# A change to a kernel

A Trainium2 kernel in raw Bass. Each change is traced through the code before it is run; then its result is given, and at the end why.

## The inputs

From the reference program:

~~~python
D_MODEL = 1024
BATCH = 1
SEQ = 512
DEPTH = 2
GRID_W = 64
CTX_LEN = 256
ROPE_THETA = 10000.0
RMS_EPS = 1e-6
GLA_HEADS = 4
GLA_DK = 64
GLA_DV = 128
GLA_RANK = 16
GLA_TAU = 16.0
GLA_CHUNK = 64
SWA_HEADS = 8
SWA_KV_HEADS = 2
SWA_HD = 64
WINDOW = 128
SWA_BLOCK = WINDOW
MLA_HEADS = 8
MLA_Q_RANK = 512
MLA_KV_RANK = 256
MLA_NOPE = 128
MLA_ROPE = 64
MLA_V = 128
MLA_BLOCK = 128
MLA_SCALE = (MLA_NOPE + MLA_ROPE) ** -0.5
N_EXPERTS = 64
TOP_K = 8
N_GROUPS = 8
TOPK_GROUPS = 4
D_EXPERT = 256
D_SHARED = 256
ROUTED_SCALE = 2.5
MOE_BLOCK = 128
EVEN_SPLITS = (GLA_HEADS * GLA_DK, GLA_HEADS * GLA_DK, GLA_HEADS * GLA_DV, GLA_HEADS * GLA_DV, GLA_RANK, GLA_RANK, SWA_HEADS * SWA_HD, SWA_KV_HEADS * SWA_HD, SWA_KV_HEADS * SWA_HD)
EVEN_IN = sum(EVEN_SPLITS)
EVEN_OUT = GLA_HEADS * GLA_DV + SWA_HEADS * SWA_HD
ODD_SPLITS = (MLA_Q_RANK, MLA_KV_RANK, MLA_ROPE)
ODD_IN = sum(ODD_SPLITS)
ODD_OUT = MLA_HEADS * MLA_V
N_EVEN = (DEPTH + 1) // 2
N_ODD = DEPTH // 2
~~~

The reference program's inputs, by name, type and shape:

~~~text
x: float32 [1, 512, 1024]
c: float32 [1, 1024]
ctx: float32 [1, 256, 1024]
c_ctx: float32 [1024]
w_mod: float32 [2, 1024, 6144]
b_mod: float32 [2, 6144]
g_mix_pre: float32 [2, 1024]
g_mix_post: float32 [2, 1024]
g_ffn_pre: float32 [2, 1024]
g_ffn_post: float32 [2, 1024]
w_in_e: float32 [1, 1024, 2336]
gla_wa2: float32 [1, 2, 16, 256]
gla_ba: float32 [1, 2, 256]
gla_norm: float32 [1, 128]
swa_sink: float32 [1, 8]
w_out_e: float32 [1, 1024, 1024]
w_in_o: float32 [1, 1024, 832]
mla_q_norm: float32 [1, 512]
mla_kv_norm: float32 [1, 256]
w_uq: float32 [1, 512, 1536]
w_ukv: float32 [1, 256, 2048]
w_out_o: float32 [1, 1024, 1024]
w_router: float32 [2, 1024, 64]
b_router: float32 [2, 64]
w_exp_gate: float32 [2, 64, 1024, 256]
w_exp_up: float32 [2, 64, 1024, 256]
w_exp_down: float32 [2, 64, 256, 1024]
w_sh_gate: float32 [2, 1024, 256]
w_sh_up: float32 [2, 1024, 256]
w_sh_down: float32 [2, 256, 1024]
~~~

## The kernel

This version passes the check below. Parts that the changes do not touch are left out, as marked.

~~~python
from contextlib import ExitStack
import numpy as np
import concourse.bass as bass
from concourse import mybir
F32 = mybir.dt.float32
I32 = mybir.dt.int32
ALU = mybir.AluOpType
ACT = mybir.ActivationFunctionType
AX = mybir.AxisListType.X
P = 128
D = 1024
KD = D // P
NCTX, NLAT = 256, 512
T = NCTX + NLAT
NT = T // P
CT = NCTX // P
DEPTH = 2
EPS = 1e-6
GH, GDK, GDV, GRANK, GTAU = 4, 64, 128, 16, 16.0
SH, SKV, SHD, WIN = 8, 2, 64, 128
MH, MQR, MKR, MN, MR, MV = 8, 512, 256, 128, 64, 128
# ... lines 22 to 97 left out
def load_mod_columns(sp, tr, layer, js, m, bcol, gcol, loaded):
    dr = tr.dram
    for s in range(2):
        for i, j in enumerate(js):
            if layer and s and j >= 2:
                continue
            sp.dma_start(m[:, s, i, :], tr.mod_raw[layer, s, j * D:(j + 1) * D].rearrange("(p k) -> p k", k=KD)) \
                .then_inc(loaded, 16)
    sp.dma_start(bcol[:], dr["b_mod"][layer, js[0] * D:(js[-1] + 1) * D].rearrange("(j p k) -> p j k", j=len(js), k=KD)) \
        .then_inc(loaded, 16)
    for i, n in enumerate(("g_mix_pre", "g_mix_post", "g_ffn_pre", "g_ffn_post")):
        sp.dma_start(gcol[:, i, :], dr[n][layer].rearrange("(p k) -> p k", k=KD)).then_inc(loaded, 16)
def start(tr):
    nc, dr = tr.nc, tr.dram
    halves, top = (slice(0, KD // 2), slice(KD // 2, KD)), (slice(0, 2), slice(SUB, SUB + 2))
    with Phase(nc) as ph:
# ... lines 114 to 121 left out
        squared, rooted = ph.sem("squared"), ph.sem("rooted")
        c_loaded, w_loaded = ph.sem("c_loaded"), [[ph.sem(f"w_loaded{i}{j}") for j in range(2)] for i in range(2)]
        silu_done, mod_done, rows_done = ph.sem("silu_done"), ph.sem("mod_done"), ph.sem("rows_done")
        turns_done, loaded, biased, ident_loaded = ph.sem("turns_done"), ph.sem("columns_loaded"), ph.sem("biased"), ph.sem("ident_loaded")
        with ph.block() as block:
            @block.sync
            def _(sp):
                sp.dma_start(c2[:, 0, :], dr["c"].rearrange("o (p k) -> (o p) k", k=KD)).then_inc(c_loaded, 16)
                sp.dma_start(c2[:, 1, :], dr["c_ctx"].rearrange("(p k) -> p k", k=KD)).then_inc(c_loaded, 16)
                w_dram = dr["w_mod"][0].rearrange("(p k) n -> p k n", k=KD)
                for i in range(2):
                    for j in range(2):
                        sp.dma_start(w[i][:, halves[j], :], w_dram[:, halves[j], i * D:(i + 1) * D]).then_inc(w_loaded[i][j], 16)
                for t in range(NT):
                    src = dr["ctx"][0, t * P:(t + 1) * P, :] if t < CT else dr["x"][0, (t - CT) * P:(t - CT + 1) * P, :]
                    sp.dma_start(tr.h[:, t, :], src).then_inc(h_loaded[t], 16)
            @block.scalar
            def _(act):
                act.dma_start(tr.ident[:], dr["c_ident"]).then_inc(ident_loaded, 16)
                act.dma_start(bcol[:], dr["b_mod"][0, 0:2 * D].rearrange("(j p k) -> p j k", j=2, k=KD)).then_inc(loaded, 16)
                act.dma_start(gcol[:, 0, :], dr["g_mix_pre"][0].rearrange("(p k) -> p k", k=KD)).then_inc(loaded, 16)
                act.wait_ge(c_loaded, 32)
                nc.scalar.activation(tr.silu_c[:].rearrange("p k s -> p s k"), c2[:], ACT.Silu).then_inc(silu_done, 1)
                for t in range(NT):
                    act.wait_ge(h_loaded[t], 16)
                    if t:
                        act.wait_ge(squared, t)
                    nc.scalar.activation(sq[:], tr.h[:, t, :], ACT.Square, accum_out=tr.h_ss[:, t:t + 1]) \
                        .then_inc(squared, 1)
                act.wait_ge(squared, NT)
                act.wait_ge(filled, 1)
                nc.scalar.activation(rt[:], tr.h_ss[:], ACT.Sqrt, bias=tr.eps[:, 0:1], scale=1.0 / D).then_inc(rooted, 1)
# ... lines 154 to 175 left out
            def _(dve):
                nc.vector.memset(tr.eps[:], EPS).then_inc(filled, 1)
                nc.vector.memset(tr.ones[:], 1.0)
                nc.vector.memset(tr.slot_row[:, :, MAXBLK:MAXBLK + 8], QUADS * T)
                nc.vector.memset(tr.blocks[:], 0)
                for i in range(2):
                    dve.wait_ge(mod_done, i + 1)
                    for b in range(2):
                        nc.vector.tensor_copy(rows[top[b], i, :], acc[i][b][top[b], :]).then_inc(rows_done, 1)
                dve.wait_ge(loaded, 32)
                dve.wait_ge(turns_done, 2)
                pre_columns(dve, tr, 0, m, bcol, gcol, biased, turned[:].rearrange("p j k s -> p s j k"))
                dve.wait_ge(rooted, 1)
                nc.vector.reciprocal(tr.h_rs[:], rt[:])
def pre_columns(dve, tr, layer, m, bcol, gcol, biased, raw=None):
# ... lines 191 to 199 left out
class ModulationEnd:
    def __init__(self, tr, ph):
        self.tr, self.nc = tr, tr.nc
# ... lines 203 to 206 left out
        self.loaded = [ph.sem(f"mod_loaded{i}") for i in range(DEPTH)]
        self.biased, self.pre_biased = ph.sem("mod_biased"), ph.sem("mod_pre_biased")
        self.rows_done, self.stored = ph.sem("mod_rows_done"), ph.sem("mod_rows_stored")
    def sync(self, sp):
        load_mod_columns(sp, self.tr, 0, (2, 3, 4, 5), self.m[0], self.bcol[0], self.gcol[0], self.loaded[0])
        load_mod_columns(sp, self.tr, 1, (0, 1, 2, 3, 4, 5), self.m[1], self.bcol[1], self.gcol[1], self.loaded[1])
# ... lines 213 to 221 left out
    def vector(self, dve):
        n = 0
        for layer in range(DEPTH):
            at = 2 * layer
            dve.wait_ge(self.loaded[layer], 16 * 13)
# ... lines 227 to 241 left out
def norm_transpose(tr, layer, uT, load_ahead):
    nc = tr.nc
    with Phase(nc) as ph:
        xn = [ph.sb(f"xn{i}", [P, D]) for i in range(2)]
        pt = [ph.ps(f"pt{i}", [P, 4, P]) for i in range(4)]
        scaled, turned, placed = ph.sem("scaled"), ph.sem("turned"), ph.sem("placed")
        placed_v = ph.sem("placed_v")
        with ph.block() as block:
            @block.sync
            def _(sp):
                load_ahead(sp)
            @block.scalar
            def _(act):
                for t in range(NT):
                    s = 1 if t < CT else 0
                    act.wait_ge(turned, 2 * t + 2)
                    for k in range(4, 8):
                        nc.scalar.activation(uT[:, k, t * P:(t + 1) * P], pt[(2 * t + 1) % 4][:, k - 4, :],
                                             ACT.Identity, bias=tr.pre_shift[:, layer, k, s:s + 1],
                                             scale=tr.pre_scale[:, layer, k, s:s + 1]).then_inc(placed, 1)
            @block.vector
            def _(dve):
                def scale(t):
                    if t >= 2:
                        dve.wait_ge(turned, 2 * (t - 1))
                    nc.vector.tensor_scalar(xn[t % 2][:], tr.h[:, t, :], tr.h_rs[:, t:t + 1], None, ALU.mult) \
                        .then_inc(scaled, 1)
                scale(0)
                for t in range(NT):
                    if t + 1 < NT:
                        scale(t + 1)
                    s = 1 if t < CT else 0
                    dve.wait_ge(turned, 2 * t + 1)
                    for k in range(4):
                        nc.vector.tensor_scalar(uT[:, k, t * P:(t + 1) * P], pt[(2 * t) % 4][:, k, :],
                                                tr.pre_scale[:, layer, k, s:s + 1], tr.pre_shift[:, layer, k, s:s + 1],
                                                ALU.mult, ALU.add).then_inc(placed_v, 1)
            @block.tensor
            def _(pe):
                for t in range(NT):
                    pe.wait_ge(scaled, t + 1)
                    for half in range(2):
                        if t >= 2:
                            pe.wait_ge(placed if half else placed_v, 4 * (t - 1))
                        for k in range(4):
                            mm = nc.tensor.transpose(pt[(2 * t + half) % 4][:, k, :],
                                                     xn[t % 2][:, half * 4 + k:D:KD], tr.ident[:])
                        mm.then_inc(turned, 1)
# ... lines 290 to 329 left out
        bank = [ph.ps(f"bank{i}", [P, 512]) for i in range(NB)]
# ... lines 331 to 355 left out
            def _(sp):
                for m, (i, s) in enumerate(items):
                    layer, n = slices[i]
                    sp.wait_ge(copied, m + 1)
                    sp.dma_start(tr.mod_raw[layer, s:s + 1, n * MC:(n + 1) * MC],
                                 rows[m % 2 * SUB:m % 2 * SUB + 1, m // 2 % ROWS, :]).then_inc(stored[m // 2 % ROWS], 16)
                for q in range(ROWS):
                    sp.wait_ge(stored[q], 16 * sum(m // 2 % ROWS == q for m in range(len(items))))
            @block.gpsimd
            def _(pool):
                for i, (layer, n) in enumerate(slices):
                    if i >= MBUF:
                        pool.wait_ge(part_done, last_item[i - MBUF])
                    pool.dma_start(wm[i % MBUF], dr["w_mod"][layer].rearrange("(p k) n -> p k n", k=KD)
                                   [:, :, n * MC:(n + 1) * MC]).then_inc(wm_loaded[i % MBUF], 16)
# ... lines 371 to 453 left out
ORDER = [list(range(NT)), list(range(CT))[::-1] + list(range(CT, NT))[::-1]]
# ... lines 455 to 467 left out
            def _(sp):
                load_ahead(sp)
            @block.gpsimd
            def _(pool):
                for i in range(2):
                    other = slice((1 - i) * GDK, (2 - i) * GDK)
                    nc.gpsimd.memset(qb[other, :, :, i, :], 0.0)
                    nc.gpsimd.memset(sm[other, :, :, i, :], 0.0)
# ... lines 476 to 496 left out
            def _(act):
                for n, c in enumerate(chunks):
                    act.wait_ge(turned, n + 1)
                    nc.scalar.copy(kbt[:, c, :, :], turn[n % 2][:]).then_inc(placed, 1)
                for s in range(NT - 1):
                    for d in range(2):
                        act.wait_ge(state, 2 * s + d + 1)
                        for i in range(2):
                            r = slice(i * GDK, (i + 1) * GDK)
                            m = nc.scalar.copy(sm[r, ORDER[d][s + 1], 2 * d:2 * d + 2, i, :], states[r, s % 2, d])
                        m.then_inc(spread, 1)
# ... lines 508 to 528 left out
def gla_outputs(tr, spare, qa, qb, kb, v, sm, gs, cat):
    nc, dr = tr.nc, tr.dram
    with Phase(nc) as ph:
# ... lines 532 to 537 left out
        ss, rt, rs = ph.sb("ss", [P, NT, GH]), ph.sb("rt", [P, NT, GH]), ph.sb("rs", [P, NT, GH])
        sc = [[ph.ps(f"sc{i}{d}", [P, GH, P]) for d in range(2)] for i in range(2)]
        op = [[ph.ps(f"o{i}{j}", [P, GH, GDV]) for j in range(2)] for i in range(2)]
        loaded, scored, masked = ph.sem("loaded"), ph.sem("scored"), ph.sem("masked")
        joined, state_done, out_added = ph.sem("joined"), ph.sem("state_done"), ph.sem("out_added")
        out_done, out_read, squared = ph.sem("out_done"), ph.sem("out_read"), ph.sem("squared")
# ... lines 544 to 546 left out
        with ph.block() as block:
            @block.sync
            def _(sp):
                sp.dma_start(mask[:], dr["c_causal"]).then_inc(loaded, 16)
                sp.dma_start(norm[:], dr["gla_norm"].to_broadcast([P, GDV])).then_inc(loaded, 16)
                modulation.sync(sp)
# ... lines 553 to 588 left out
            def _(dve):
                dve.wait_ge(loaded, 32)
# ... lines 591 to 600 left out
                def finish(c):
                    o = cat[:, c, 0:GH * GDV]
                    dve.wait_ge(rooted, c + 1)
                    nc.vector.reciprocal(rs[:, c, :], rt[:, c, :]).then_inc(inverted, 1)
                    dve.wait_ge(inverted, c + 1)
                    by_head = o.rearrange("p (h e) -> p h e", h=GH)
                    nc.vector.tensor_tensor(by_head, by_head, rs[:, c, :].unsqueeze(2).to_broadcast([P, GH, GDV]), ALU.mult) \
# ... lines 608 to 625 left out
            def _(act):
                def square(c):
                    act.wait_ge(out_added, c + 1)
                    if c:
                        act.wait_ge(squared, c)
                    for head in range(GH):
                        mm = nc.scalar.activation(sq[:, head, :], cat[:, c, head * GDV:(head + 1) * GDV], ACT.Square,
                                                  accum_out=ss[:, c, head:head + 1])
                    mm.then_inc(squared, 1)
                    act.wait_ge(squared, c + 1)
                    nc.scalar.activation(rt[:, c, :], ss[:, c, :], ACT.Sqrt, bias=tr.eps[:, 0:1], scale=1.0 / GDV).then_inc(rooted, 1)
                for c in range(NT):
                    act.wait_ge(state_done, c + 1)
                    nc.scalar.copy(cat[:, c, 0:GH * GDV].rearrange("p (h e) -> p h e", h=GH), op[c % 2][0][:]) \
                        .then_inc(out_read, 1)
                    if c:
                        square(c - 1)
                square(NT - 1)
            @block.gpsimd
            def _(pool):
                pool.wait_ge(loaded, 32)
                for c in range(NT):
                    g = gs[:, c, :].rearrange("p (h e) -> p h e", h=GH)
                    nc.gpsimd.tensor_tensor(g, g, norm[:].unsqueeze(1).to_broadcast([P, GH, GDV]), ALU.mult) \
                        .then_inc(gated, 1)
def local_attention(tr, sqT, skT, sv, cat, qkT, aT, qa, kb, carry):
# ... lines 652 to 656 left out
    def keys(t):
        if t < CT:
            return list(range(CT)), 0
        near = [j for j in (t - 1, t, t + 1) if CT <= j < NT]
        return list(range(CT)) + near, (1 if t == CT else 0)
    with Phase(nc) as ph:
        s = [ph.sb(f"s{i}", [P, SH, NK]) for i in range(2)]
        pT = ph.sb("pT", [P, CT + 3, SH, P])
# ... lines 665 to 676 left out
        reset = pT[:, CT + 2].rearrange("p h n -> p (h n)")[:, 0:T]
# ... lines 678 to 689 left out
        loaded, scored, masked = ph.sem("loaded"), ph.sem("scored"), ph.sem("masked")
# ... lines 691 to 703 left out
        with ph.block() as block:
            @block.sync
            def _(sp):
                sp.dma_start(mask[:], dr["c_band"]).then_inc(loaded, 16)
                sp.dma_start(sink[:], dr["swa_sink"].to_broadcast([P, SH])).then_inc(loaded, 16)
                sp.dma_start(swap[:], dr["c_swap"]).then_inc(rope_loaded, 16)
                sp.dma_start(rope, dr["c_rope"]).then_inc(rope_loaded, 16)
                sp.wait_ge(cleared, 1)
                for d in range(2):
                    sp.dma_start(wa[d * GRANK:(d + 1) * GRANK, d, :], dr["gla_wa2"][0, d]).then_inc(wa_loaded, 16)
                    sp.dma_start(ba[:, 2 * d:2 * d + 2], dr["gla_ba"][0, d].rearrange("(j p) -> p j", p=P),
                                 allow_slow_non_contiguous=True) \
                        .then_inc(wa_loaded, 16)
            @block.gpsimd
            def _(pool):
                pool.wait_ge(rope_loaded, 32)
                for n, x in enumerate(rotating):
                    pool.wait_ge(swapped, n + 1)
                    nc.gpsimd.tensor_tensor(x, x, rope[:, 0, :], ALU.mult).then_inc(cosines, 1)
                for x in range(4):
                    pool.wait_ge(factor_k, x + 1)
                    nc.gpsimd.tensor_tensor(kb[:, x, :], kb[:, x, :], qkT[:, 2 + x % 2, :], ALU.mult)
            @block.tensor
            def _(pe):
                def score(t, head):
                    near = keys(t)[0][CT:]
# ... lines 730 to 735 left out
                    if t == CT and head == 0:
# ... lines 737 to 809 left out
            def _(dve):
# ... lines 811 to 814 left out
                dve.wait_ge(loaded, 32)
# ... lines 816 to 870 left out
                def decays_between(t, i):
                    if 1 <= t < CT + 1 and i in (2, 5):
# ... lines 873 to 1032 left out
def router_weights(tr):
    return tr.slot_row[:, :, 0:2 * NE].bitcast(F32)
def mix_out(tr, layer, cat, vT, tiles, w, w_loaded, router_loaded):
    nc = tr.nc
    n_t = len(tiles)
    kinds = [0, 1] if tiles[0] < CT else [0]
    with Phase(nc) as ph:
        ph.adopt([w_loaded])
        mb = ph.sb("mod_b", [P, 3, len(kinds), D])
        cT = [ph.sb(f"cT{i}", [P, KD, P]) for i in range(2)]
        tmp = [ph.sb(f"tmp{i}", [P, D]) for i in range(2)]
        row = [ph.sb(f"row{i}", [P, D]) for i in range(2)]
        sq = ph.sb("sq", [P, D])
        ss, rt, rs = ph.sb("ss", [P, 2, n_t]), ph.sb("rt", [P, 2, n_t]), ph.sb("rs", [P, 2, n_t])
        cb = [ph.ps(f"cb{i}", [P, 4, P]) for i in range(2)]
        yb = [ph.ps(f"yb{i}", [P, D]) for i in range(2)]
        vb = [ph.ps(f"vb{i}", [P, 4, P]) for i in range(2)]
        loaded = ph.sem("vectors_loaded")
        cat_turned, cat_v, cat_a = ph.sem("cat_turned"), ph.sem("cat_placed_v"), ph.sem("cat_placed_a")
        y_done, squared, rooted, inverted = ph.sem("y_done"), ph.sem("squared"), ph.sem("rooted"), ph.sem("inverted")
        y_scaled, h_done, scaled, row_done = ph.sem("y_scaled"), ph.sem("h_done"), ph.sem("scaled"), ph.sem("row_done")
        row_stored = [ph.sem(f"row_stored{i}") for i in range(2)]
        v_turned, v_v, v_a = ph.sem("v_turned"), ph.sem("v_placed_v"), ph.sem("v_placed_a")
        with ph.block() as block:
            @block.sync
            def _(sp):
                sp.dma_start(router_weights(tr), tr.dram["w_router"][layer].rearrange("(p q k) e -> p q (k e)", q=QUADS, k=2)) \
                    .then_inc(router_loaded, 16)
                for i in range(3):
                    for s in kinds:
                        sp.dma_start(mb[:, i, s, :], mod_vector(tr, layer, i, s)).then_inc(loaded, 16)
                for n, t in enumerate(tiles):
                    sp.wait_ge(row_done, n + 1)
                    sp.dma_start(tr.rows_x[t * P:(t + 1) * P, :], row[n % 2][:]).then_inc(row_stored[n % 2], 16)
                sp.wait_ge(row_stored[0], 16 * ((n_t + 1) // 2))
                sp.wait_ge(row_stored[1], 16 * (n_t // 2))
            @block.tensor
            def _(pe):
                def turn_cat(n):
                    for half in range(2):
                        if n:
                            pe.wait_ge(cat_a if half else cat_v, n)
                        for k in range(4):
                            mm = nc.tensor.transpose(cb[half][:, k, :], cat[:, tiles[n], half * 4 + k:D:KD], tr.ident[:])
                        mm.then_inc(cat_turned, 1)
                def turn_v(n):
                    pe.wait_ge(row_done, n + 1)
                    for half in range(2):
                        if n:
                            pe.wait_ge(v_a if half else v_v, n)
                        for k in range(4):
                            mm = nc.tensor.transpose(vb[half][:, k, :], row[n % 2][:, half * 4 + k:D:KD], tr.ident[:])
                        mm.then_inc(v_turned, 1)
                turn_cat(0)
                pe.wait_ge(w_loaded, 16)
                for n in range(n_t):
                    if n + 1 < n_t:
                        turn_cat(n + 1)
                    pe.wait_ge(cat_v, n + 1)
                    pe.wait_ge(cat_a, n + 1)
                    if n >= 2:
                        pe.wait_ge(y_scaled, n - 1)
                    for half in range(2):
                        for k in range(KD):
                            mm = nc.tensor.matmul(yb[n % 2][:, half * 512:(half + 1) * 512], cT[n % 2][:, k, :],
                                                  w[:, k, half * 512:(half + 1) * 512],
                                                  start=(k == 0), stop=(k == KD - 1))
                    mm.then_inc(y_done, 1)
                    if n:
                        turn_v(n - 1)
                turn_v(n_t - 1)
            @block.scalar
            def _(act):
                def place_cat(n):
                    act.wait_ge(cat_turned, 2 * n + 2)
                    if n >= 2:
                        act.wait_ge(y_done, n - 1)
                    nc.scalar.copy(cT[n % 2][:, 4:8, :], cb[1][:]).then_inc(cat_a, 1)
                def root(n, which, src):
                    if 2 * n + which:
                        act.wait_ge(squared, 2 * n + which)
                    nc.scalar.activation(sq[:], src, ACT.Square, accum_out=ss[:, which, n:n + 1]).then_inc(squared, 1)
                    act.wait_ge(squared, 2 * n + which + 1)
                    nc.scalar.activation(rt[:, which, n:n + 1], ss[:, which, n:n + 1], ACT.Sqrt,
                                         bias=tr.eps[:, 0:1], scale=1.0 / D).then_inc(rooted, 1)
                def place_v(n):
                    act.wait_ge(v_turned, 2 * n + 2)
                    nc.scalar.copy(vT[:, tiles[n], 4:8, :], vb[1][:]).then_inc(v_a, 1)
                place_cat(0)
                for n, t in enumerate(tiles):
                    if n + 1 < n_t:
                        place_cat(n + 1)
                    act.wait_ge(y_done, n + 1)
                    root(n, 0, yb[n % 2][:])
                    act.wait_ge(h_done, n + 1)
                    root(n, 1, tr.h[:, t, :])
                    if n:
                        place_v(n - 1)
                place_v(n_t - 1)
            @block.vector
            def _(dve):
                def place_cat(n):
                    dve.wait_ge(cat_turned, 2 * n + 1)
                    if n >= 2:
                        dve.wait_ge(y_done, n - 1)
                    nc.vector.tensor_copy(cT[n % 2][:, 0:4, :], cb[0][:]).then_inc(cat_v, 1)
                def place_v(n):
                    dve.wait_ge(v_turned, 2 * n + 1)
                    nc.vector.tensor_copy(vT[:, tiles[n], 0:4, :], vb[0][:]).then_inc(v_v, 1)
                def invert(n, which):
                    dve.wait_ge(rooted, 2 * n + which + 1)
                    nc.vector.reciprocal(rs[:, which, n:n + 1], rt[:, which, n:n + 1]).then_inc(inverted, 1)
                    dve.wait_ge(inverted, 2 * n + which + 1)
                place_cat(0)
                dve.wait_ge(loaded, 16 * 3 * len(kinds))
                for n, t in enumerate(tiles):
                    s = 1 if t < CT else 0
# ... lines 1150 to 1178 stand in the diff
PAIRS_AT, LAST_AT, LAST_BUT_ONE_AT, STORED_AT, STEADY_AT, OVER_AT = (2 * NE + i for i in range(6))
EARLY_AT = P
def tile_major(cat):
    return cat[:].rearrange("p t (k c) -> p t k c", k=KD)
PRELOADED = 3
def carve(flat, *sizes):
    at, parts = 0, []
    for n in sizes:
        parts.append(flat[:, at:at + n])
        at += n
    return parts
def route(tr, layer, vT, picks, tiles, ring, xg, s_hT, s_sg, gu_landed, down_landed, router_loaded):
    nc, dr = tr.nc, tr.dram
    n_t = len(tiles)
    HALF, HOTS, SHARED, SCRATCH = n_t // 2, 2, 4, 3
    order = load_order(layer)
    with Phase(nc) as ph:
        sel, m8, lT = carve(ring[:, SCRATCH, :], n_t * NE, n_t * NG * 8, HALF * P)
        wr, sel = router_weights(tr), sel.rearrange("p (n e) -> p n e", e=NE)
        m8, lT = m8.rearrange("p (n g x) -> p n g x", g=NG, x=8), lT.rearrange("p (n t) -> p n t", t=P)
        _, in_block, in_row, repeat, iota = carve(ring[:, 0, :], n_t * (2 * NE + TOPK), HOTS * TOPK * MAXBLK,
                                                  HOTS * TOPK * P, QUADS * P, P)
        repeat = repeat.rearrange("p (q n) -> p q n", q=QUADS)
        in_block = in_block.rearrange("p (h k n) -> p h k n", h=HOTS, k=TOPK)
        in_row = in_row.rearrange("p (h k n) -> p h k n", h=HOTS, k=TOPK)
        bias = ph.sb("bias", [P, NE])
        before, name = ph.sb("before", [P, P]), ph.sb("name", [P, NT, TOPK])
        sorting = ph.sb("sorting", [P, 9, NE])
        rank_at, wide_of, ready, limit, steady, is_filler, home = (sorting[:, x, :] for x in range(7))
        own, favour = sorting[:, 7, 0:1], sorting[:, 8, :]
        quad, row_of = ph.sb("quad", [P, 1]), ph.sb("row_of", [P, 1])
        A, B = [P, n_t, NE], [P, TOPK, MAXBLK]
        dest, d8, weight = picks
        score = ph.sb("score", A)
        chosen = ph.sb("chosen", [P, n_t + 1, NE])
        grp, grp2, top4 = ph.sb("grp", [P, n_t, 12]), ph.sb("grp2", [P, n_t, 12]), ph.sb("top4", [P, n_t, 8])
        g8, pen, top = ph.sb("g8", [P, n_t, 8]), ph.sb("pen", [P, n_t, NG]), ph.sb("top", [P, n_t, 8])
        wsum, wrec = ph.sb("wsum", [P, n_t]), ph.sb("wrec", [P, n_t])
        E = [P, NE]
        count, lanes_i = ph.sb("count", E, I32), ph.sb("lanes_i", E, I32)
        lanes, order_key, base, one64 = (ph.sb(x, E) for x in ("lanes", "order_key", "base", "one64"))
        junk = [ph.sb(f"junk{i}", E) for i in range(4)]
        col = {x: ph.sb(x, [P, 1]) for x in ("key_col", "lanes_col", "larger", "code_col", "late", "fits", "held",
                                             "lane_home", "fillers_in", "lane_word", "free_col")}
        places, codes = ph.sb("places", [P, 2, NE]), ph.sb("codes", E)
        ordered = ph.sb("ordered", [P, 2, NE])
        thirds, alone_i = ph.sb("thirds", E, I32), ph.sb("alone_i", E, I32)
        rest, ends, turns, lags, lane_ends, lane_starts, lane_n, turn_ends, begun, kinds, last_use, over, mine, lane_over, lane_mine = \
            (ph.sb(x, E) for x in ("rest", "ends", "turns", "lags", "lane_ends", "lane_starts", "lane_n", "turn_ends", "begun",
                                   "kinds", "last_use", "over", "mine", "lane_over", "lane_mine"))
        cols = ph.sb("cols", [P, 3])
        latest, newest, halves = ph.sb("latest", [P, 3]), ph.sb("newest", [1, 1]), ph.sb("halves", [1, 2], I32)
        total = ph.sb("total", [REST + 1, 2])
        total_i = ph.sb("total_i", [REST + 1, 2], I32)
        K8 = [P, n_t, TOPK]
        code, rank_i, kind_i, lag_i, step_i, inner_i, lane_i, third_i, slot, block_i, row_i = \
            (ph.sb(x, K8, I32) for x in ("code", "rank_i", "kind_i", "lag_i", "step_i", "inner_i", "lane_i", "third_i",
                                         "slot", "block_i", "row_i"))
        limit8, flex, lead, cut, near, apart8, at_block, at_row = \
            (ph.sb(x, K8) for x in ("limit8", "flex", "lead", "cut", "near", "apart8", "at_block", "at_row"))
# ... lines 1239 to 1252 left out
        loaded, tabled = ph.sem("bias_loaded"), ph.sem("tables_loaded")
# ... lines 1254 to 1262 left out
        with ph.block() as block:
            @block.sync
            def _(sp):
                sp.dma_start(bias[:], dr["b_router"][layer:layer + 1].to_broadcast([P, NE])).then_inc(loaded, 16)
# ... lines 1267 to 1284 left out
            def _(pe):
                pe.wait_ge(router_loaded, 16)
                for k in range(KD):
                    for hf in range(2):
                        lo = tiles[0] + hf * HALF
# ... lines 1290 to 1292 left out
                def shared_part(first, count):
                    for x in range(first, first + count):
# ... lines 1295 to 1301 left out
                        mm = shared_product(nc, s_gu[g % 3], ring, vT, tiles, parts[g], breadth, k)
# ... lines 1303 to 1344 left out
            def _(act):
                for i, x in enumerate(("w_sh_gate", "w_sh_up")):
                    d = ring[:, 4, 0:2 * KD * DE].rearrange("p (i k n) -> p i k n", i=2, k=KD)[:, i]
                    act.dma_start(d, dr[x][layer].rearrange("(p k) n -> p k n", k=KD)).then_inc(s_loaded, 16)
                act.wait_ge(logits, 1)
                nc.scalar.activation(score[:].rearrange("p (s n) e -> p s (n e)", s=2), lg[:, :, 0:HALF * NE],
                                     ACT.Sigmoid).then_inc(scored, 1)
                for g in range(here):
                    m, cols = g // 2, slice(0, breadth * P)
                    act.wait_ge(s_done, g + 1)
                    if m >= 2:
                        act.wait_ge(s_made, m - 1)
                    if g % 2 == 0:
                        nc.scalar.activation(s_sg[m % 2][:, cols], s_gu[g % 3][:, cols], ACT.Silu).then_inc(s_read, 1)
                    else:
                        nc.scalar.copy(s_up[m % 2][:, cols], s_gu[g % 3][:, cols]).then_inc(s_read, 1)
            @block.gpsimd
            def _(pool):
                for q in range(2):
                    nc.gpsimd.memset(xg[q][:], 0.0)
                for m in range(here // 2):
                    h, f, _ = parts[2 * m]
                    pool.wait_ge(s_read, 2 * m + 2)
                    nc.gpsimd.tensor_tensor(s_hT[:, f, h * breadth:(h + 1) * breadth, :].rearrange("p n t -> p (n t)"),
                                            s_sg[m % 2][:, 0:breadth * P], s_up[m % 2][:, 0:breadth * P], ALU.mult).then_inc(s_made, 1)
            @block.vector
            def _(dve):
# ... lines 1372 to 1382 left out
                dve.wait_ge(loaded, 16)
# ... lines 1384 to 1454 left out
                nc.vector.tensor_scalar(kinds[:], steady, -3.0, fits, ALU.add, ALU.mult)
# ... lines 1456 to 1458 left out
                link(nc.vector.scalar_tensor_tensor(kinds[:], junk[0][:], 4.0, kinds[:], ALU.mult, ALU.add))
                link(nc.vector.tensor_scalar(kinds[:], kinds[:], 3.0, None, ALU.add))
                link(nc.vector.scalar_tensor_tensor(junk[1][:], rank_at, col["larger"][:, 0:1], kinds[:],
# ... lines 1462 to 1544 left out
                for n, t in enumerate(tiles):
# ... lines 1546 to 1567 left out
def experts(tr, layer, cat, ring, xg, picks, tiles, s_hT, s_sg, gu_landed, down_landed):
# ... lines 1569 to 1571 left out
    n_t = len(tiles)
# ... lines 1573 to 1577 left out
    kinds = [0, 1] if tiles[0] < CT else [0]
# ... lines 1579 to 1584 left out
    with Phase(nc) as ph:
# ... lines 1586 to 1596 left out
        yb = [y4[:, i, :] for i in range(2)]
        ph.adopt(gu_landed + down_landed)
        y_done, shared_landed = ph.sem("y_done"), ph.sem("shared_landed")
# ... lines 1600 to 1614 left out
        ss, rt, rs = ph.sb("ss", [P, n_t]), ph.sb("rt", [P, n_t]), ph.sb("rs", [P, n_t])
# ... lines 1616 to 1620 left out
        added, squared, rooted = ph.sem("added"), ph.sem("squared"), ph.sem("rooted")
        h_squared, h_rooted = ph.sem("h_squared"), ph.sem("h_rooted")
        inverted, scaled, h_done, out_stored = ph.sem("inverted"), ph.sem("scaled"), ph.sem("h_done"), ph.sem("out_stored")
# ... lines 1624 to 1626 left out
        def table(eng, at, low, high, row=REST):
            return eng.value_load(tr.blocks[row:row + 1, at:at + 1], min_val=low, max_val=high)
# ... lines 1629 to 1644 left out
        with ph.block() as block:
            @block.sync
            def _(sp):
                def entry(row, at, low, high):
                    return sp.value_load(tr.blocks[row:row + 1, bass.ds(at, 1)], min_val=low, max_val=high)
# ... lines 1650 to 1654 left out
                def begin_down(kind, x, e, freed):
                    slot = x % S1 if kind == "steady" else S1 + x % S2
                    place = homes[x % S1] if kind == "steady" else filler_homes[x % S2]
                    if freed is not None:
                        sp.wait_ge(y_done, freed)
# ... lines 1660 to 1685 left out
                with sp.If(steady_steps > STEADY[layer]):
                    with sp.Fori(0, -(-(MOST[layer] - STEADY[layer]) // S1)) as o:
                        with sp.If(o * S1 + STEADY[layer] < steady_steps):
                            for j in range(S1):
                                g = o * S1 + (STEADY[layer] + j)
                                slot = (STEADY[layer] + j) % S1
                                with sp.If(g < steady_steps):
# ... lines 1693 to 1696 left out
                                    sp.wait_ge(y_done, freed)
# ... lines 1698 to 1702 left out
                sp.wait_ge(y_done, over)
                sp.wait_ge(y_done, freed[0])
# ... lines 1705 to 1708 left out
                for j, (n, k) in enumerate(seq):
                    if j in GOT_FROM[1:]:
                        sp.wait_ge(y_done, freed[GOT_FROM.index(j)])
# ... lines 1712 to 1718 left out
                    sp.dma_start(got[j % BUFS], y[tiles[n], :, TOPK - 1 - k, :]).then_inc(fetched[j % BUFS], 16)
                if last:
                    for n, t in enumerate(tiles):
                        sp.wait_ge(h_done, n + 1)
                        sp.dma_start(tr.out[0, (t - CT) * P:(t - CT + 1) * P, :], tr.h[:, t, :]).then_inc(out_stored, 16)
                    sp.wait_ge(out_stored, 16 * n_t)
            @block.gpsimd
            def _(pool):
# ... lines 1727 to 1770 left out
                for s in kinds:
                    pool.dma_start(post[:, s, :], mod_vector(tr, layer, 3, s)).then_inc(post_loaded, 16)
            @block.tensor
            def _(pe):
# ... lines 1775 to 1799 left out
                def down(q, g, s, turn, word, read=True):
# ... lines 1801 to 1807 left out
                    for half in range(2):
                        cols = slice(half * 512, (half + 1) * 512)
                        for k in range(2):
                            for j, rows in enumerate(lane):
                                mm = nc.tensor.matmul(yb[half][rows, :], hT[q][:, k, rows], (mine if j else other)[:, k, cols],
                                                      start=(k == 0), stop=(k == 1))
                    mm.then_inc(y_done, 1)
# ... lines 1815 to 1830 left out
                for x, g in enumerate(left):
                    for k in range(KD):
                        mm = shared_product(nc, s_gu[x], ring, vT, tiles, parts[g], breadth, k)
# ... lines 1834 to 1884 left out
            def _(act):
# ... lines 1886 to 1888 left out
                def read_y(q, g, n16):
                    act.wait_ge(y_done, g + 1)
                    if n16 is not None:
                        act.wait_ge(stored[q], n16)
                    nc.scalar.copy(ys[q][:, 512:D], yb[1]).then_inc(y_a, 1)
# ... lines 1894 to 1914 left out
                def place_y(n):
                    act.wait_ge(taken, by_pe.index(seq.index((n, for_pe[n][-1]))) + 1)
                    nc.scalar.copy(cat[:, tiles[n], :].rearrange("p (i n) -> p i n", i=2),
                                   y_of[n % 2]).then_inc(s_y_placed, 1)
                def root(n):
                    act.wait_ge(shared_added, n + 1)
                    if n:
                        act.wait_ge(squared, n)
                    nc.scalar.activation(sq, f[n % HELD], ACT.Square, accum_out=ss[:, n:n + 1]).then_inc(squared, 1)
                    act.wait_ge(squared, n + 1)
                    nc.scalar.activation(rt[:, n:n + 1], ss[:, n:n + 1], ACT.Sqrt, bias=tr.eps[:, 0:1],
                                         scale=1.0 / D).then_inc(rooted, 1)
                def square_h(n):
                    act.wait_ge(h_done, n + 1)
                    if n:
                        act.wait_ge(h_squared, n)
                    nc.scalar.activation(h_sq, tr.h[:, tiles[n], :], ACT.Square,
                                         accum_out=tr.h_ss[:, tiles[n]:tiles[n] + 1]).then_inc(h_squared, 1)
# ... lines 1933 to 1950 left out
            def _(dve):
# ... lines 1952 to 1964 left out
                def read_y(q, g, n16):
                    dve.wait_ge(y_done, g + 1)
                    if n16 is not None:
                        dve.wait_ge(stored[q], n16)
                    nc.vector.tensor_copy(ys[q][:, 0:512], yb[0]).then_inc(y_v, 1)
# ... lines 1970 to 1985 left out
                third = (len(tiles) + 2) // 3
# ... lines 1987 to 1999 left out
                pick_weights(range(2 * third, len(tiles)))
# ... lines 2001 to 2012 left out
                def finish(n):
                    t = tiles[n]
                    if n == 0:
                        dve.wait_ge(post_loaded, 16 * len(kinds))
                    dve.wait_ge(rooted, n + 1)
                    nc.vector.reciprocal(rs[:, n:n + 1], rt[:, n:n + 1]).then_inc(inverted, 1)
                    dve.wait_ge(inverted, n + 1)
                    if n >= 2:
                        dve.wait_ge(h_done, n - 1)
                    nc.vector.scalar_tensor_tensor(fs[n % 2], f[n % HELD], rs[:, n:n + 1],
                                                   post[:, 1 if t < CT else 0, :], ALU.mult, ALU.mult) \
                        .then_inc(scaled, 1)
                    dve.wait_ge(scaled, n + 1)
                    nc.vector.tensor_tensor(tr.h[:, t, :], tr.h[:, t, :], fs[n % 2], ALU.add).then_inc(h_done, 1)
                for d, j in enumerate(by_dve):
# ... lines 2028 to 2030 left out
                    if k == 1:
                        if n >= HELD:
                            dve.wait_ge(scaled, n - HELD + 1)
# ... lines 2034 to 2039 left out
                    if k == TOPK - 1 and n % 2:
                        for i in (n - 1, n):
# ... lines 2042 to 2044 left out
                            nc.vector.tensor_tensor(fi, fi, cat[:, tiles[i], :], ALU.add).then_inc(shared_added, 1)
# ... lines 2046 to 2061 left out
def feed_forward(tr, layer, cat, tiles, router_loaded):
    n_t = len(tiles)
    with ExitStack() as st:
# ... lines 2065 to 2072 left out
        route(tr, layer, tile_major(cat), picks, tiles, ring, xg, s_hT, s_sg, gu_landed, down_landed, router_loaded)
        experts(tr, layer, cat, ring, xg, picks, tiles, s_hT, s_sg, gu_landed, down_landed)
# ... lines 2075 to 2078 left out
def shared_product(nc, out, ring, vT, tiles, part, breadth, k):
    h, f, i = part
    w = ring[:, 4, 0:2 * KD * DE].rearrange("p (i k n) -> p i k n", i=2, k=KD)
    lo = tiles[0] + h * breadth
    return nc.tensor.matmul(out[:, 0:breadth * P].rearrange("p (n t) -> p n t", t=P), w[:, i, k, f:DE:2],
                            vT[:, lo:lo + breadth, k, :], start=(k == 0), stop=(k == KD - 1))
def load_w_in_o(eng, tr, w, loaded):
    w_dram = tr.dram["w_in_o"][0].rearrange("(p k) n -> p k n", k=KD)
    eng.dma_start(w[:, :, ODD_IN:KR2], w_dram[:, :, ODD_IN - MR:ODD_IN]).then_inc(loaded, 16)
    eng.dma_start(w[:, :, 0:ODD_IN], w_dram).then_inc(loaded, 16)
def load_w_uq(eng, tr, wn, wr, loaded):
    uq = tr.dram["w_uq"][0].rearrange("(p k) (h n) -> k p h n", k=MQR // P, h=MH)
    for k in range(MQR // P):
        eng.dma_start(wn[:, k], uq[k][:, :, 0:MN]).then_inc(loaded, 16)
        eng.dma_start(wr[:, k], uq[k][:, :, MN:MN + MR]).then_inc(loaded, 16)
def odd_project(tr, uT, cqT, ckvT, krT, w, w_loaded, load_ahead):
# ... lines 2095 to 2097 left out
    with Phase(nc) as ph:
# ... lines 2099 to 2101 left out
        ss, rt, rs = ph.sb("ss", [P, NT, 2]), ph.sb("rt", [P, NT, 2]), ph.sb("rs", [P, NT, 2])
        row = [ph.sb(f"row{i}", [P, MQR + MKR]) for i in range(2)]
# ... lines 2104 to 2107 left out
        loaded, rope_done, down_done = ph.sem("loaded"), ph.sem("rope_done"), ph.sem("down_done")
        squared, rooted, inverted = ph.sem("squared"), ph.sem("rooted"), ph.sem("inverted")
        rows_done, turned, placed = ph.sem("rows_done"), ph.sem("turned"), ph.sem("placed")
        with ph.block() as block:
            @block.sync
            def _(sp):
                sp.dma_start(gq[:], dr["mla_q_norm"][0].rearrange("(p k) -> p k", k=KQ)).then_inc(loaded, 16)
                sp.dma_start(gk[:], dr["mla_kv_norm"][0].rearrange("(p k) -> p k", k=KK)).then_inc(loaded, 16)
                load_ahead(sp)
            @block.tensor
            def _(pe):
# ... lines 2119 to 2124 left out
                def down(t):
# ... lines 2126 to 2128 left out
                    if t >= CT:
# ... lines 2130 to 2136 left out
                def turn(t):
# ... lines 2138 to 2140 left out
                    if t >= CT:
                        for k in range(KQ):
                            nc.tensor.transpose(tq[:, k, :], row[t % 2][:, k:MQR:KQ], tr.ident[:])
                    for k in range(KK):
                        mm = nc.tensor.transpose(tk[:, k, :], row[t % 2][:, MQR + k:MQR + MKR:KK], tr.ident[:])
# ... lines 2146 to 2152 left out
            def _(act):
                for hf in range(2):
                    act.wait_ge(rope_done, hf + 1)
                    nc.scalar.copy(krT[:, hf * HALF:(hf + 1) * HALF], rb[hf][:, 0:HALF])
                n = 0
                for t in range(NT):
                    act.wait_ge(down_done, t + 1)
                    for i, (src, width) in enumerate(((qb[t % 2][:], MQR), (kb[t % 2][:, 0:MKR], MKR))):
                        if i == 0 and t < CT:
                            continue
                        if n:
                            act.wait_ge(squared, n)
                        nc.scalar.activation(sq[:, 0:width], src, ACT.Square, accum_out=ss[:, t, i:i + 1]) \
                            .then_inc(squared, 1)
                        n += 1
                        act.wait_ge(squared, n)
                        nc.scalar.activation(rt[:, t, i:i + 1], ss[:, t, i:i + 1], ACT.Sqrt, bias=tr.eps[:, 0:1],
                                             scale=1.0 / width).then_inc(rooted, 1)
            @block.vector
            def _(dve):
                dve.wait_ge(loaded, 32)
                n = 0
                def place(t):
                    dve.wait_ge(turned, t + 1)
                    if t >= CT:
                        q = t - CT
# ... lines 2179 to 2183 left out
                for t in range(NT):
                    first = 0 if t >= CT else 1
                    n += 2 - first
                    dve.wait_ge(rooted, n)
                    nc.vector.reciprocal(rs[:, t, first:2], rt[:, t, first:2]).then_inc(inverted, 1)
# ... lines 2189 to 2191 left out
                    if t >= CT:
                        nc.vector.tensor_scalar(row[t % 2][:, 0:MQR], qb[t % 2][:], rs[:, t, 0:1], None, ALU.mult)
                    nc.vector.tensor_scalar(row[t % 2][:, MQR:MQR + MKR], kb[t % 2][:, 0:MKR], rs[:, t, 1:2], None,
# ... lines 2195 to 2212 left out
        bank = [ph.ps(f"bank{i}", [P, 512]) for i in range(NB)]
# ... lines 2214 to 2229 left out
            def _(sp):
                sp.dma_start(wk[:].rearrange("p k h n -> p k (h n)"),
                             dr["w_ukv"][0].rearrange("(p k) n -> p k n", k=KK)).then_inc(kv_loaded, 16)
                sp.dma_start(swap[:], dr["c_swap"]).then_inc(rope_loaded, 16)
                sp.dma_start(rope[:], dr["c_rope"]).then_inc(rope_loaded, 16)
            @block.gpsimd
            def _(pool):
                pool.wait_ge(rope_loaded, 32)
                for n, x in enumerate(rotating):
                    pool.wait_ge(swapped, n + 1)
                    nc.gpsimd.tensor_tensor(x, x, rope[:, 0, :], ALU.mult).then_inc(cosines, 1)
# ... lines 2241 to 2295 left out
            def _(act):
                for n, job in enumerate(jobs):
                    if engines[n] == "act":
                        dst, cnt = target(*job)
                        act.wait_ge(product, n + 1)
                        nc.scalar.copy(dst, bank[n % NB][:, 0:cnt]).then_inc(read_act, 1)
def latent_attention(tr, qnT, qrT, knT, krT, v, cat, spare, load_ahead):
# ... lines 2303 to 2317 left out
    with Phase(nc) as ph:
# ... lines 2319 to 2339 left out
        with ph.block() as block:
            @block.sync
            def _(sp):
                sp.wait_ge(attended, 2)
                load_ahead(sp)
# ... lines 2345 to 2414 left out
            def _(dve):
# ... lines 2416 to 2429 left out
                def norm(couple, i):
# ... lines 2431 to 2437 left out
                    nc.vector.tensor_tensor(cat[:, CT:NT, h * MV:(h + 1) * MV], turn[n % 2][:],
# ... lines 2439 to 2485 left out
def odd_mixer(tr, layer):
    nc = tr.nc
    with ExitStack() as st:
# ... lines 2489 to 2491 left out
        with ExitStack() as st:
# ... lines 2493 to 2512 left out
            mix_out(tr, layer, cat, tile_major(cat), list(range(CT, NT)), w, out_loaded, router_loaded)
        feed_forward(tr, layer, cat, list(range(CT, NT)), router_loaded)
def build(nc, dram, out):
    tr = Trunk(nc, dram, out)
# ... lines 2517 to 2520 left out
        tr.h = sb("h", [P, NT, D])
        tr.slot_pair = sb("slot_pair", [P, MAXBLK + 8], I32)
        tr.slot_row, tr.blocks = sb("slot_row", [P, QUADS, MAXBLK + 8], I32), sb("blocks", [REST + 1, MAXBLK + 16], I32)
        tr.w8 = sb("w8", [P, NT, TOPK])
        tr.pre_scale, tr.pre_shift = sb("pre_scale", [P, DEPTH, KD, 2]), sb("pre_shift", [P, DEPTH, KD, 2])
        tr.silu_c = sb("silu_c", [P, KD, 2])
        tr.h_ss, tr.h_rs = sb("h_ss", [P, NT]), sb("h_rs", [P, NT])
        tr.ident, tr.ones, tr.eps = sb("ident", [P, P]), sb("ones", [P, P]), sb("eps", [P, 1])
        tr.mod_raw = nc.dram_tensor("mod_raw", [DEPTH, 2, 6 * D], F32)
        tr.mod_row = nc.dram_tensor("mod_row", [DEPTH, 4, 2, D], F32)
        tr.rows_x = nc.dram_tensor("rows_x", [T, D], F32)
        tr.rows_y = nc.dram_tensor("rows_y", [T * TOPK, D], F32)
# ... lines 2533 to 2606 left out
~~~

## The check

Each version is built for the chip and then run in the instruction-level simulator with its race detector on. The run must end, and the outputs must be finite and agree with the reference within bounds. A version can fail by a data race, a semaphore race, a deadlock, NaN or inf, wrong values, a read of memory that it has not written, or a refusal by the build. The simulator fills memory that was never written with NaN and refuses most reads of bytes that still belong to an earlier tile.

## Change 1, to the kernel above

~~~diff
--- before.py
+++ after.py
@@ -1150,29 +1150,26 @@
                     if n + 1 < n_t:
                         place_cat(n + 1)
                     invert(n, 0)
-                    if n >= 2:
-                        dve.wait_ge(row_done, n - 1)
-                    nc.vector.scalar_tensor_tensor(tmp[n % 2][:], yb[n % 2][:], rs[:, 0, n:n + 1], mb[:, 0, s, :],
+                    if n:
+                        dve.wait_ge(h_done, n)
+                    nc.vector.scalar_tensor_tensor(tmp[0][:], yb[n % 2][:], rs[:, 0, n:n + 1], mb[:, 0, s, :],
                                                    ALU.mult, ALU.mult).then_inc(y_scaled, 1)
                     dve.wait_ge(y_scaled, n + 1)
-                    nc.vector.tensor_tensor(tr.h[:, t, :], tr.h[:, t, :], tmp[n % 2][:], ALU.add).then_inc(h_done, 1)
+                    nc.vector.tensor_tensor(tr.h[:, t, :], tr.h[:, t, :], tmp[0][:], ALU.add).then_inc(h_done, 1)
                     dve.wait_ge(h_done, n + 1)
+                    if n:
+                        dve.wait_ge(row_done, n)
+                    nc.vector.tensor_tensor(tmp[1][:], tr.h[:, t, :], mb[:, 1, s, :], ALU.mult).then_inc(scaled, 1)
+                    dve.wait_ge(scaled, n + 1)
                     invert(n, 1)
-                    nc.vector.scalar_tensor_tensor(tmp[n % 2][:], tr.h[:, t, :], rs[:, 1, n:n + 1], mb[:, 1, s, :],
-                                                   ALU.mult, ALU.mult).then_inc(scaled, 1)
+                    if n >= 2:
+                        dve.wait_ge(row_stored[n % 2], 16 * (n // 2))
+                        dve.wait_ge(v_turned, 2 * (n - 1))
+                    nc.vector.scalar_tensor_tensor(row[n % 2][:], tmp[1][:], rs[:, 1, n:n + 1], mb[:, 2, s, :],
+                                                   ALU.mult, ALU.add).then_inc(row_done, 1)
                     if n:
                         place_v(n - 1)
                 place_v(n_t - 1)
-            @block.gpsimd
-            def _(pool):
-                pool.wait_ge(loaded, 16 * 3 * len(kinds))
-                for n, t in enumerate(tiles):
-                    s = 1 if t < CT else 0
-                    pool.wait_ge(scaled, n + 1)
-                    if n >= 2:
-                        pool.wait_ge(row_stored[n % 2], 16 * (n // 2))
-                        pool.wait_ge(v_turned, 2 * (n - 1))
-                    nc.gpsimd.tensor_tensor(row[n % 2][:], tmp[n % 2][:], mb[:, 2, s, :], ALU.add).then_inc(row_done, 1)
 WORDS, OWNERS, FREED, REST = 0, 1, 2, 32
 BESIDE = 1024
 FILLER_AT, FILLER_END_AT = 0, NE
~~~

### Trace

1. The diff touches only `mix_out`.
- Hunk a: the wait `row_done >= n-1` becomes `h_done >= n`. The gated product and the residual add use `tmp[0]` in place of `tmp[n % 2]`.
- Hunk b: a new wait `row_done >= n`, a new DVE `tensor_tensor` writing `tmp[1] = h * mb[:, 1, s]` that increments `scaled`, and a wait `scaled >= n+1`, all ahead of `invert(n, 1)`.
- Hunk c: a DVE `scalar_tensor_tensor` writes `row[n % 2]` from `tmp[1]`, `rs[:, 1, n]` and `mb[:, 2, s]`, and increments `row_done`. The waits on `row_stored` and `v_turned` move to DVE.
- Hunk d: the gpsimd block is deleted with its waits on `loaded`, `scaled`, `row_stored` and `v_turned`.
- No shape, allocation or PSUM bank changes. The printed call has `tiles` 2..5, n_t = 4. The layer 0 call is left out; n_t = 6 is traced as the larger case.

2. Arithmetic. Before: `tmp = (h * rs) * mb1`, then `row = tmp + mb2`. After: `tmp[1] = h * mb1`, then `row = (tmp[1] * rs) + mb2`, from `ALU.mult, ALU.add`. The order (in0 op0 scalar) op1 in1 matches the `finish` use in `experts`. The products are regrouped, so only fp32 rounding differs. Could that rounding flip a router choice? Only on a near tie in the data, which cannot be read from the code.

3. Operand legality. The new `tensor_tensor` has two SBUF inputs, [128, 1024] each, both from partition 0. The new `scalar_tensor_tensor` has `tmp[1]`, `mb[:, 2, s, :]` and the pointer scalar `rs[:, 1, n:n + 1]`, all in SBUF from partition 0. The Trainium skill, "VectorE: DVE Perf Modes", says differing start partitions are refused and that two inputs in different quadrants can hang. Equal starts avoid both.

4. `tmp[0]`. The write is in the `y_scaled` instruction, the read in the `h_done` add. Read after write: `dve.wait_ge(y_scaled, n + 1)` stands between them. Write after read: trip n writes after `dve.wait_ge(h_done, n)`, and the value n comes from trip n-1's add, the last reader. n=0 has no earlier reader; n=1 needs 1; n=5 needs 5. Each is already met by the previous trip's `wait_ge(h_done, n + 1)`.

5. `tmp[1]`. Its only writer is the new `tensor_tensor`, its only reader the row instruction. The first read, at n=0, follows `dve.wait_ge(scaled, 1)`, so the bytes are written. Does trip n overwrite it while trip n-1's row instruction still reads? `dve.wait_ge(row_done, n)` needs the n-th increment, which is that instruction's completion: 1 at n=1, 3 at n=3, 5 at n=5. `scaled` has one incrementer, DVE, once per trip.

6. `tr.h[:, t, :]`. The new read follows `dve.wait_ge(h_done, n + 1)`. ACT reads the same tile in `root(n, 1, ...)` after `act.wait_ge(h_done, n + 1)`. The new read now runs before `invert(n, 1)`, so both may overlap. Both are SBUF reads, and the phase writes tile t only once, earlier.

7. `mb` and `rs`. The pool's `loaded` wait is gone, and `mb[:, 2]` is now read by DVE. DVE has `dve.wait_ge(loaded, 16 * 3 * len(kinds))` before the loop: 96 for six DMAs, 48 for three. That is the full count of all DMAs on that semaphore, so every slice has landed. `rs[:, 1, n]` is read as a pointer scalar, which the same skill page warns is stale without a semaphore. `invert` ends in `dve.wait_ge(inverted, 2 * n + which + 1)`, which supplies it.

8. `row[n % 2]`, write after read. The readers are SP's store and PE's `turn_v`.
- SP: `row_stored[n % 2] >= 16 * (n // 2)`. n=2 needs 16 on slot 0 (store 0); n=3 needs 16 on slot 1 (store 1); n=4 needs 32 (stores 0, 2); n=5 needs 32 (stores 1, 3).
- Could a later store fill the count early? Store n waits for `row_done >= n+1`, which comes after this wait. One DMA per slot is in flight.
- PE: `turn_v(m)` adds 2, so `turn_v(n-2)` ends at 2(n-2)+2 = 2(n-1): 2 at n=2, 8 at n=5. This equals the wait. The increment sits on the last transpose of each half, and the Trainium skill, "TensorE: Matmul & The Clock Gate", states that matmuls start and end in program order.

9. `row[n % 2]`, read after write. `sp.wait_ge(row_done, n + 1)` and `pe.wait_ge(row_done, n + 1)` are unchanged. `row_done` still rises once per trip from one engine, ending at n_t. SP's final waits, 48 and 48 for n_t = 6, 32 and 32 for n_t = 4, match the stores.

10. Deadlock. The `v_turned` wait now blocks DVE itself. Does `turn_v(n-2)` need anything DVE does later?
- It needs `row_done >= n-1` (DVE trip n-2), `v_v >= n-2` (`place_v(n-3)`, end of DVE trip n-2) and `v_a >= n-2` (end of ACT trip n-2).
- DVE trip n-1 ended with `place_v(n-2)`, waiting `v_turned >= 2n-3`. Only the second half is outstanding.
- ACT's `place_v(n-3)` follows `root(n-2, 1)`, and DVE trip n-1 already waited on ACT's roots of trip n-1. So `v_a` has been issued and the second half completes.

11. The run by hand. DVE: `place_cat(0)`, `place_cat(1)` (needs `cat_turned >= 3`; PE's `turn_cat(1)` needs `cat_v >= 1`, given). PE runs matmul 0, ACT `root(0, 0)`, DVE reaches `h_done` 1, `scaled` 1; ACT `root(0, 1)` gives `rooted` 2; `row_done` becomes 1.
- Trip 1: PE did `turn_cat(2)` once `cat_v`, `cat_a` reached 2, then matmul 1, then `turn_v(0)` with `row_done` 1. DVE's `place_cat(2)` needs `cat_turned >= 5` and `y_done >= 1`, both met. The trip ends with `row_done` 2 and `place_v(0)`.
- Trip 2: matmul 2 needs `cat_v` 3 and `y_scaled` 1. DVE needs `v_turned` 2, given by `turn_v(0)`.
- Last trip 5: PE's `turn_v(4)` needs `row_done` 5 and `v_v` 4, from DVE trip 4. `turn_v(5)` needs `row_done` 6 and `v_v` 5, from `place_v(4)` in trip 5. The final `place_v(5)` needs 11 of 12. No cycle appears.

12. PSUM. The `yb[n % 2]` read still follows `invert(n, 0)`, hence ACT's Square of that tile; PE's `y_scaled >= n-1` wait is intact. `place_v` is the new row instruction's neighbour and touches `vb[0]` and `vT` only.

13. Phase end. The `Phase` class is left out. The last row write is awaited by SP and PE through `row_done`, and the last `scaled` by DVE.

14. Forecast. No step found a race, a miscount, a cycle or an illegal operand. The riskiest new access is the overwrite of the single `tmp[1]` buffer, closed by `dve.wait_ge(row_done, n)`; next is the `row[n % 2]` write, closed by the two moved waits. A rounding-driven router flip is the remaining small risk. The version should pass.

Verdict before the run: it passes the check (chance of passing: 93 in 100).

### Result

The version passed the check.

## Why change 1 passed

A near version failed with a data race:

~~~text
PsumBankConflict: PSUM bank conflict (core 0): Activation READ(p7_yb0) and the earlier DVE READ(p7_yb0) both use PSUM bank 2, partitions 0-31, and nothing orders them: the earlier instruction is DVE instruction #872 and engine Activation is only synchronized with DVE instructions through #870.
Prior Instruction I-4649 : DVE TensorTensor wait:S[p7_y_done]>=1 out=[dt.float32@p7_tmp0_set:[[1024, 128], [1, 1024]]] in=[dt.float32@p7_yb0_set:[[1024, 128], [1, 1024]], dt.float32@p7_mod_b_set+1024:[[6144, 128], [1, 1024]]] op=AluOpType.mult  update:S[p7_y_scaled]++1
[cut]
~~~

From that version to this one:

~~~diff
--- before.py
+++ after.py
@@ -1093,5 +1093,4 @@
                     if n >= 2:
                         pe.wait_ge(y_scaled, n - 1)
-                        pe.wait_ge(squared, 2 * (n - 2) + 1)
                     for half in range(2):
                         for k in range(KD):
@@ -1151,13 +1150,14 @@
                     if n + 1 < n_t:
                         place_cat(n + 1)
-                    dve.wait_ge(y_done, n + 1)
+                    invert(n, 0)
+                    if n:
+                        dve.wait_ge(h_done, n)
+                    nc.vector.scalar_tensor_tensor(tmp[0][:], yb[n % 2][:], rs[:, 0, n:n + 1], mb[:, 0, s, :],
+                                                   ALU.mult, ALU.mult).then_inc(y_scaled, 1)
+                    dve.wait_ge(y_scaled, n + 1)
+                    nc.vector.tensor_tensor(tr.h[:, t, :], tr.h[:, t, :], tmp[0][:], ALU.add).then_inc(h_done, 1)
+                    dve.wait_ge(h_done, n + 1)
                     if n:
                         dve.wait_ge(row_done, n)
-                    nc.vector.tensor_tensor(tmp[0][:], yb[n % 2][:], mb[:, 0, s, :], ALU.mult).then_inc(y_scaled, 1)
-                    dve.wait_ge(y_scaled, n + 1)
-                    invert(n, 0)
-                    nc.vector.scalar_tensor_tensor(tr.h[:, t, :], tmp[0][:], rs[:, 0, n:n + 1], tr.h[:, t, :],
-                                                   ALU.mult, ALU.add).then_inc(h_done, 1)
-                    dve.wait_ge(h_done, n + 1)
                     nc.vector.tensor_tensor(tmp[1][:], tr.h[:, t, :], mb[:, 1, s, :], ALU.mult).then_inc(scaled, 1)
                     dve.wait_ge(scaled, n + 1)
~~~

The easiest place to break was the DVE read of the PSUM tile `yb[n % 2]`, which ACT also reads in `root(n, 0, yb[n % 2][:])`. The Trainium skill, "PSUM — Partial Sum Buffer", states the rule: two engines on one bank and quadrant at once collide, read against read included, and the readers mostly get wrong data.

The passing version keeps `invert(n, 0)` ahead of the `y_scaled` instruction. Its `dve.wait_ge(rooted, 2 * n + which + 1)` is met by the Sqrt, which ACT issues only after `act.wait_ge(squared, 2 * n + which + 1)`. ACT's Square of `yb` is therefore complete before DVE reads it.

The near version hoisted that read: `tensor_tensor(tmp[0][:], yb[n % 2][:], mb[:, 0, s, :], ALU.mult)` waited on `y_done` and, from n=1, on DVE's own `row_done`, with `invert(n, 0)` after it. ACT's Square waits on the same `y_done` value, so nothing ordered the two. The message shows it: I-4649 has `wait:S[p7_y_done]>=1`, reads `p7_yb0`, and meets an Activation read in bank 2; that Square is ACT's only read of `yb` in `mix_out`.

The passing version hoists only the second product, whose operand `tr.h` is in SBUF. Its single `tmp[1]` is guarded by `dve.wait_ge(row_done, n)`; a version without that wait is not run.

On a chip. No chip run of this version is shown, and a pass in the simulator leaves that open.

The trace in hindsight. The forecast was right. Step 12 decided it: the `yb[n % 2]` read "still follows `invert(n, 0)`", hence ACT's Square. It gave this one line and did not cite the bank rule, and step 14 ranked `tmp[1]` above it. Step 6 closed the hoisted `tr.h` read as two SBUF reads, and steps 5 and 8 closed the buffer reuse.

Step 1 assumed n_t = 6 for the left-out layer 0 call; the message's `p7_mod_b` row of 6144 elements is 3 × 2 × 1024, which confirms two kinds. Step 13 rested on the left-out `Phase` class. The pass settles step 2's router-flip doubt for these inputs in the simulator.

To carry over. When a DVE instruction is moved ahead of a wait such as `invert`, check whether its operand is a PSUM tile that ScalarE also reads: reads by these two engines of one bank and quadrant need an order, while their reads of an SBUF tile do not.
